# A change to a kernel

A Trainium2 kernel in Tile. Each change is traced through the code before it is run; then its result is given, and at the end why.

## The inputs

From the reference program:

~~~python
D_MODEL = 1024
BATCH = 1
SEQ = 256
DEPTH = 4
N_MIXERS = 3
D_FF = 4 * D_MODEL
RMS_EPS = 1e-6
Q_BLOCK = 128
N_BUCKETS = 32
MAX_DISTANCE = 128
N_BIAS_HEADS = 16
A_HEADS = 16
A_HEAD_DIM = 64
IDX_HEADS = 8
IDX_DIM = 64
TOPK_MAX = 256
A_IN = A_HEADS * A_HEAD_DIM + 2 * A_HEAD_DIM + IDX_HEADS * IDX_DIM + IDX_DIM + IDX_HEADS
B_HEADS = 16
B_KV_HEADS = 4
B_HEAD_DIM = 64
WINDOW = 128
B_IN = (B_HEADS + 2 * B_KV_HEADS) * B_HEAD_DIM
C_HEADS = 16
C_Q_RANK = 256
C_KV_RANK = 128
C_NOPE = 64
C_ROPE = 32
C_V = 64
C_QK = C_NOPE + C_ROPE
C_IN = C_Q_RANK + C_KV_RANK + C_ROPE
ROPE_THETA = 10000.0
N_A = (DEPTH + 2) // 3
N_B = (DEPTH + 1) // 3
N_C = DEPTH // 3
kernel_name = "hybrid_dsa_swa_mla_trunk"
_drawn_inputs = setup_inputs
def setup_inputs(seed: int = 0) -> dict:
    key = jax.random.key(seed)
    ks = jax.random.split(key, 24)
    f32 = jnp.float32
    def w(k, shape, fan_in):
        return jax.random.normal(k, shape, f32) * fan_in ** -0.5
    def gain(k, shape):
        return 1.0 + 0.02 * jax.random.normal(k, shape, f32)
    x = jax.random.normal(ks[0], (BATCH, SEQ, D_MODEL), f32)
    start = jax.random.randint(ks[1], (BATCH, 1), 0, 1024, dtype=jnp.int32)
    positions = start + jnp.arange(SEQ, dtype=jnp.int32)[None, :]
    return {
        'x': x,
        'positions': positions,
        'rel_bias': 0.5 * jax.random.normal(ks[2], (N_BUCKETS, N_BIAS_HEADS), f32),
        'norm_mix': gain(ks[3], (DEPTH, D_MODEL)),
        'norm_mlp': gain(ks[4], (DEPTH, D_MODEL)),
        'w_up': w(ks[5], (DEPTH, D_MODEL, D_FF), D_MODEL),
        'w_down': w(ks[6], (DEPTH, D_FF, D_MODEL), D_FF),
        'a_w_in': w(ks[7], (N_A, D_MODEL, A_IN), D_MODEL),
        'a_q_gain': gain(ks[8], (N_A, A_HEAD_DIM)),
        'a_k_gain': gain(ks[9], (N_A, A_HEAD_DIM)),
        'a_w_out': w(ks[10], (N_A, A_HEADS * A_HEAD_DIM, D_MODEL), A_HEADS * A_HEAD_DIM),
        'b_w_in': w(ks[11], (N_B, D_MODEL, B_IN), D_MODEL),
        'b_q_gain': gain(ks[12], (N_B, B_HEAD_DIM)),
        'b_k_gain': gain(ks[13], (N_B, B_HEAD_DIM)),
        'b_sinks': jax.random.normal(ks[14], (N_B, B_HEADS), f32),
        'b_w_out': w(ks[15], (N_B, B_HEADS * B_HEAD_DIM, D_MODEL), B_HEADS * B_HEAD_DIM),
        'c_w_in': w(ks[16], (N_C, D_MODEL, C_IN), D_MODEL),
        'c_q_a_gain': gain(ks[17], (N_C, C_Q_RANK)),
        'c_w_q_b': w(ks[18], (N_C, C_Q_RANK, C_HEADS * C_QK), C_Q_RANK),
        'c_kv_a_gain': gain(ks[19], (N_C, C_KV_RANK)),
        'c_w_kv_b': w(ks[20], (N_C, C_KV_RANK, C_HEADS * (C_NOPE + C_V)), C_KV_RANK),
        'c_q_gain': gain(ks[21], (N_C, C_QK)),
        'c_k_gain': gain(ks[22], (N_C, C_QK)),
        'c_w_out': w(ks[23], (N_C, C_HEADS * C_V, D_MODEL), C_HEADS * C_V),
    }
def setup_inputs(seed=0):
    import zlib
    import numpy as np
    out = dict(_drawn_inputs(seed))
    spreads = {}
    factors = {'a_q_gain': 6.987,
     'a_k_gain': 7.351,
     'b_q_gain': 8.0,
     'b_k_gain': 8.0,
     'c_q_a_gain': 8.0,
     'c_kv_a_gain': 8.0,
     'c_q_gain': 8.0,
     'c_k_gain': 8.0}
    for name, (base, spread) in spreads.items():
        noise = np.random.default_rng([zlib.crc32(name.encode()), seed]).standard_normal(out[name].shape)
        drawn = base * np.exp(spread * noise) if base else spread * noise
        out[name] = __import__('jax').numpy.asarray(drawn.astype(out[name].dtype))
    for name, factor in factors.items():
        out[name] = (out[name] * factor).astype(out[name].dtype)
    return out
~~~

## The kernel

This version passes the check below. Parts that the changes do not touch are left out, as marked.

~~~python
import math
from contextlib import ExitStack
import numpy as np
import concourse.bass as bass
import concourse.tile as tile
from concourse import mybir
F32 = mybir.dt.float32
F32R = mybir.dt.float32r
BF16 = mybir.dt.bfloat16
I32 = mybir.dt.int32
AF = mybir.ActivationFunctionType
ALU = mybir.AluOpType
AX = mybir.AxisListType
PSUM = bass.MemoryType.PSUM
DRAM = bass.MemoryType.DRAM
P = 128
S = 256
D = 1024
KT = 8
FF = 4096
NH = 16
EPS = 1e-6
NEG = -1e30
TAKEN = -3.4e38
TAKEN_T = -3.0e38
LAYERS = (("A", 0), ("B", 0), ("C", 0), ("A", 1))
QB, SQB, WARM = 3, 3, 18
ACT_SET = "natural_log_exp_and_others"
B_PAIRS = [(4 * g + i, 4 * (g + 1) + i) for g in (0, 2) for i in range(4)]
C_ID, C_ONE, C_BLK, C_DUP, C_CAUS, C_BLK2, C_FREQ = 0, 128, 256, 384, 512, 896, 898
C_N = C_FREQ + 16
G_NORM = 0
G_AQ, G_AK, G_BQ, G_BK = 64, 66, 68, 69
G_CQA, G_CKVA, G_CQ, G_CK = 70, 72, 73, 74
# ... lines 35 to 40 stand in the diff
    "C": dict(chain=0.3, soft=0.8, exps=0.75, turn=1.6, copy=1.5, late=6.0, second=3.0, room=2, low="pool"),
    "mlp": dict(chain=0.3, soft=0.8, exps=1.5, turn=0.8, copy=1.0, late=2.0, second=0.0, room=2, low="any"),
}
PIECES, UNIT_US, MARGIN = 4, 5.6, 1.0
# ... lines 45 to 51 stand in the diff
    @staticmethod
    def span(ap):
        t = ap.tensor
        if str(getattr(t, "space", "")).endswith(bass.MemoryType.PSUM):
            return t.name, 0, 1 << 30
        row = ap.ap[0][0]
        lo = ap.offset % row if row else ap.offset
        return t.name, lo, lo + sum(st * (n - 1) for st, n in ap.ap[1:] if st > 0) + 1
    @staticmethod
    def size(ap):
        n = 1
        for k in ap.shape[1:]:
            n *= k
        return n
    def ready(self, aps):
        r = 0.0
        for ap in aps:
            name, lo, hi = self.span(ap)
            for a, b, end, _ in self.wrote.get(name, ()):
                if a < hi and lo < b and end > r:
                    r = end
        return r
    def seed(self, ap, end):
        self.wrote[ap.tensor.name] = [(0, 1 << 30, end, "slot")]
    def last(self, name):
        return max([e for _, _, e, _ in self.wrote.get(name, ())] + list(self.read.get(name, {}).values()) + [0.0])
    def book(self, eng, op, args, kw):
        is_ap = lambda x: hasattr(x, "tensor") and hasattr(x, "ap")
        outs = [kw["out"]] if "out" in kw else [args[0]] if args and is_ap(args[0]) else []
        if is_ap(kw.get("accum_out")):
            outs.append(kw["accum_out"])
        ins = [x for x in list(args) + list(kw.values()) if is_ap(x) and not any(x is o for o in outs)]
        pitch, tail = self.cost(eng, op, args, kw, outs, ins)
        start = self.t[eng]
        for ap in ins:
            name, lo, hi = self.span(ap)
            for a, b, end, e in self.wrote.get(name, ()):
                if a < hi and lo < b:
                    start = max(start, end + (0.06 if e != eng else 0.03) if eng != "pe" or e != "pe" else start)
        for ap in outs:
            name, lo, hi = self.span(ap)
            for a, b, end, e in self.wrote.get(name, ()):
                if a < hi and lo < b and e != eng:
                    start = max(start, end + 0.06)
            for e, end in self.read.get(name, {}).items():
                if e != eng:
                    start = max(start, end + 0.06)
        if eng in self.both:
            big = [x for x in ins if self.size(x) > 1 and not str(getattr(x.tensor, "space", "")).endswith(bass.MemoryType.PSUM)]
            if eng == "pool" or len(big) > 1 or (self.fast(op) and big and not str(getattr(outs[0].tensor, "space", "")).endswith(bass.MemoryType.PSUM)):
                for a, b in self.both["pool" if eng == "dve" else "dve"]:
                    if a <= start < b:
                        start = b
                self.both[eng] = self.both[eng][-7:] + [(start, start + pitch)]
# ... lines 106 to 112 stand in the diff
            r[eng] = max(r.get(eng, 0.0), end)
        for ap in outs:
            name, lo, hi = self.span(ap)
            w = [x for x in self.wrote.get(name, ()) if not (lo <= x[0] and x[1] <= hi)]
            self.wrote[name] = w + [(lo, hi, end, eng)]
    @staticmethod
    def fast(op):
        return op in ("tensor_scalar", "tensor_copy")
    def cost(self, eng, op, args, kw, outs, ins):
        if eng == "sp":
            return 0.1, 0.0
        n = max([self.size(x) for x in outs + ins] or [1])
        if eng == "pe":
            if op == "transpose":
                pitch, half = 0.109, False
            else:
                w, x = args[1], args[2]
                cols, rows = self.size(x), w.shape[0]
                half = rows <= 64 or self.size(w) <= 64
                kind = str(x.dtype)
                if kind.endswith("float32r"):
                    pitch, half = cols / 2400 + 0.0115 + (0.003 if cols > 256 else 0.0), False
                elif kind.endswith("float32"):
                    pitch = 2 * max(0.112 if self.size(w) > 64 else 0.06, cols / 1200 + 0.003)
                else:
                    pitch = cols / 1200
                if half:
                    pitch /= 2
            if half != self.half:
                self.half = half
                pitch += 0.09
            return pitch, 0.16
        src = [x for x in ins if self.size(x) > 1]
        if eng == "dve":
            if op in ("max", "match_replace"):
                return (0.11 if op == "max" else 0.17) + n * 0.00102, 0.07
            if self.fast(op) and not any(str(getattr(x.tensor, "space", "")).endswith(bass.MemoryType.PSUM) for x in outs + ins):
                return 0.1 + n * 0.00052, 0.07
            return 0.1 + (0.035 if n > 64 else 0.0) + n * 0.00102 + (0.09 if "accum_out" in kw else 0.0), 0.07
        if eng == "act":
            return 0.13 + n * 0.00083 + (0.05 if len(ins) > 1 else 0.0) + (0.09 if "accum_out" in kw else 0.0), 0.08
        return 0.2 + n * 0.0021, 0.05
class Engine:
    def __init__(self, real, name, clock):
        self.real, self.name, self.clock = real, name, clock
    def __getattr__(self, op):
        f = getattr(self.real, op)
        def call(*args, **kw):
# ... lines 161 to 173 left out
        self.real, self.bufs, self.clock, self.held = real, bufs, clock, {}
# ... lines 175 to 186 left out
class Net:
    def __init__(self, ctx, tc, a, layers=LAYERS, mlp=True):
        self.ctx, self.tc, self.a = ctx, tc, a
        self.clk = Clock()
        self.nc = Chip(tc.nc, self.clk)
        self.layers, self.mlp_on = layers, mlp
        mk = lambda name, bufs, **kw: Pool(ctx.enter_context(tc.tile_pool(name=name, bufs=bufs, **kw)), bufs, self.clk)
        self.const = mk("const", 1)
        self.act = mk("act", 1)
        self.big = mk("big", 1)
        self.stage = mk("stage", 3)
# ... lines 198 to 202 left out
        self.have, self.waiting, self.chains = set(), {}, {}
        self.banks, self.left, self.stretch = [0.0] * 8, 0.0, 1.0
        self.low, self.w, self.clear = "any", WANTED["mlp"], 0.0
# ... lines 206 to 217 left out
    def pool(self, name, bufs=2):
        net = self
        class Scope:
            def __enter__(s):
                s.cm = net.tc.tile_pool(name=name, bufs=bufs)
                return Pool(s.cm.__enter__(), bufs, net.clk)
# ... lines 224 to 227 left out
    def bank(self, shape, name):
# ... lines 229 to 231 left out
        self.clk.seed(t, self.banks.pop(0))
        return t
    def drop(self, t):
        self.banks.append(self.clk.last(t.tensor.name))
        self.banks.sort()
    @property
    def now(self):
        return self.clk.t["pe"]
    def defer(self, eng, deps, slack, fn, key=None):
        r = self.clk.ready(deps)
        self.n_tasks += 1
        self.later.append((eng, r, r + slack, self.n_tasks, fn, key))
    def run(self, e, eng=None):
        self.later.remove(e)
        if e[0] == "any":
            t = self.clk.t
            if eng is None:
                eng = self.low if e[5][0] == "w" and self.low != "any" else "any"
# ... lines 250 to 254 left out
    def pump(self):
        t = self.clk.t
        while True:
# ... lines 258 to 260 left out
            for e in self.later:
                if e[1] > now or (best is not None and (e[2], e[3]) >= (best[2], best[3])):
                    continue
                if e[0] == "any":
                    low = self.low if e[5][0] == "w" else "any"
                    if low == "pool":
# ... lines 267 to 272 left out
                    elif low == "any" and free["pool"] and t["dve"] > now + 0.5:
# ... lines 274 to 283 left out
    def need(self, key):
        while True:
            e = next((e for e in self.later if e[5] == key), None)
            if e is None:
                return
            self.run(e)
# ... lines 290 to 301 left out
    def ok(self, keys, aps=()):
        return all(k in self.have for k in keys) and self.clk.ready(aps) <= self.now + 0.1
# ... lines 304 to 311 left out
    def until(self, cond, fill=True):
        n = 0
        while True:
# ... lines 315 to 320 left out
            self.clk.t["pe"] += 0.05
            n += 1
            assert n < 4000, "nothing goes on"
    def fill(self, us=None):
        end = self.now + (us or 0)
        while self.queue and (us is None or self.now < end):
            if not self.step() and self.queue:
                self.clk.t["pe"] += 0.05
            self.pump()
    def load(self, limit=1 << 30):
        while self.n_started < min(len(self.seq), limit) and sum(u["low"] < u["n"] for u in self.units) < 3:
            src, n = self.seq[self.n_started]
            st = self.stage.tile([P, n], F32, tag="st", name="st")
            self.units.append({"st": st, "n": n, "done": 0, "low": 0, "hi": None, "id": self.n_started, "piece": n // PIECES})
# ... lines 335 to 340 left out
    def next_unsplit(self):
        return next(((i, u) for i, u in enumerate(self.units) if u["done"] < u["n"]), (None, None))
    def split_due(self):
# ... lines 344 to 347 left out
        if self.clk.ready([u["st"][:, c]]) > self.now:
# ... lines 349 to 351 left out
    def split(self, limit=1 << 30):
# ... lines 353 to 361 left out
        def low(eng):
            e = nc.vector if eng == "dve" else nc.gpsimd
            e.tensor_tensor(u["lo"][:, c], u["st"][:, c], u["hi"][:, c].bitcast(F32), op=ALU.subtract)
            u["low"] = c.stop
            if last:
                self.load(limit)
        self.defer("any", [u["hi"][:, c]], self.w["late"], low, ("w", u["id"]))
    def unit(self):
# ... lines 370 to 373 left out
        self.need(("w", u["id"]))
# ... lines 375 to 381 left out
    def chain(self, tag, key):
        if tag in self.chains and self.chains[tag] != key:
            self.need(self.chains[tag])
        self.chains[tag] = key
    def rsqrt(self, ss, shape, inv_n, tag, key, pool=None, then=None, bank=None):
# ... lines 387 to 391 left out
        def mean():
            self.chain(tag, key)
            nc.vector.tensor_scalar(v, ss, float(inv_n), EPS, op0=ALU.mult, op1=ALU.add)
            self.defer("act", [v], self.w["chain"], guess, key)
        def guess():
            nc.scalar.activation(y, v, AF.Ln)
            nc.scalar.activation(y, y, AF.Exp, scale=-0.5)
            nc.scalar.activation(ss, y, AF.Square)
            self.defer("dve", [ss], self.w["chain"], newton, key)
        def newton():
            nc.vector.scalar_tensor_tensor(ss, ss, -0.5, v, op0=ALU.mult, op1=ALU.mult)
            nc.vector.scalar_tensor_tensor(out, ss, 1.5, y, op0=ALU.add, op1=ALU.mult)
            if then is not None:
                then(out)
            if bank is not None:
                self.drop(bank)
            self.mark(key)
        self.defer("dve", [ss], self.w["chain"], mean, key)
        return out
    def rsqrt_of(self, ss, a2, a, out, shape, inv_n, tag, key, pool=None, bank=True, when="rx2", then=None):
        nc = self.nc
        pool = pool or self.small
        v = pool.tile(shape, F32, tag=tag + "v", name="rs_v", bufs=1)
        y = pool.tile(shape, F32, tag=tag + "y", name="rs_y", bufs=1)
        def mean():
            self.chain(tag, key)
            nc.vector.scalar_tensor_tensor(v, ss, float(inv_n), a2.to_broadcast(shape), op0=ALU.mult, op1=ALU.mult)
            self.defer("act", [v], self.w["chain"], guess, key)
        def guess():
            nc.scalar.activation(y, v, AF.Ln, bias=self.eps)
            nc.scalar.activation(y, y, AF.Exp, scale=-0.5)
            nc.scalar.activation(ss, y, AF.Square)
            for blk in range(2):
                nc.scalar.activation(y[:, blk], y[:, blk], AF.Copy, scale=a[:, blk, :])
            self.defer("dve", [ss, y], self.w["chain"], newton, key)
        def newton():
            nc.vector.scalar_tensor_tensor(ss, v, EPS, ss, op0=ALU.add, op1=ALU.mult)
            nc.vector.tensor_scalar(ss, ss, -0.5, 1.5, op0=ALU.mult, op1=ALU.add)
            nc.vector.tensor_tensor(out, ss, y, op=ALU.mult)
            if bank:
                self.drop(ss)
            if then is not None:
                then()
            self.mark(key)
        self.on(when, lambda: self.defer("dve", [ss, a2], self.w["chain"], mean, key))
    def norm_begin(self, gi):
        self.gi = gi
        self.xs = self.act.tile([P, KT, 2, S], F32R, tag="xs", name="xs")
# ... lines 440 to 446 stand in the diff
        def low():
# ... lines 448 to 458 stand in the diff
        if self.nsq == 1:
            nc.scalar.activation(self.ssq, self.xT[:, c, :], AF.Square)
            return
        n = self.nsq
        self.need(("sqa", n - SQB))
        sq = self.small.tile([P, S], F32, tag="sqt", name="sqt", bufs=SQB)
        nc.scalar.activation(sq, self.xT[:, c, :], AF.Square)
        def add():
            nc.gpsimd.tensor_tensor(self.ssq, self.ssq, sq, op=ALU.add)
            self.nadd += 1
            if self.nadd == KT - 1:
                self.mark("ssq")
        if self.nsq == 2:
            self.nadd = 0
        self.defer("pool", [sq], self.w["copy"], add, ("sqa", n))
    def first_squares(self, b):
        nc = self.nc
        sq = self.bank([P, 2, S], "sq")
        c = 2 * b
        def squares():
            if b == 0:
                nc.scalar.activation(self.ssq, self.xT[:, 0, :], AF.Square)
                nc.scalar.activation(sq[:, 1, :], self.xT[:, 1, :], AF.Square)
            else:
                nc.scalar.activation(sq, self.xT[:, c : c + 2, :], AF.Square)
            self.defer("dve", [sq], self.w["copy"], sums, "ssq")
        def sums():
            for i in range(0 if b else 1, 2):
                nc.vector.tensor_tensor(self.ssq, sq[:, i, :], self.ssq, op=ALU.add)
            self.drop(sq)
            self.nsq += 2
            if self.nsq == KT:
                self.mark("ssq")
            else:
                self.first_squares(b + 1)
        self.defer("act", [self.xT[:, c : c + 2, :]], self.w["late"], squares, "ssq")
    def norm_end(self, wide=True, natural=False):
        nc = self.nc
        self.until(lambda: self.ok(["ssq"], [self.ssq]))
        if natural:
            pn = self.bank([P, 2, 1], "ps_sn")
            for blk in range(2):
                nc.tensor.matmul(pn[:, blk, :], self.ssq[:, blk * P : (blk + 1) * P], self.ones[:, 0:1],
                                 start=True, stop=True, skip_group_check=True)
            self.rx2 = self.small.tile([P, 2, 1], F32, tag="rx2", name="rx2")
            def squared(r):
                def square():
                    nc.scalar.activation(self.rx2, r, AF.Square)
# ... lines 507 to 513 left out
    def residual(self, halves, cs, drop):
        nc = self.nc
        x = self.xT[:, cs[0], :] if len(cs) == 1 else self.xT[:, cs[0] : cs[-1] + 1, :]
        def add():
            for h in halves:
                nc.vector.tensor_tensor(x, x, h, op=ALU.add)
            self.drop(drop)
            if self.gi_next is not None:
                for c in cs:
                    self.norm_chunk(c)
# ... lines 524 to 528 left out
    def chunk(self, c):
        b = c if ("x", c) in [e[5] for e in self.later] else c - c % 2
        if ("xs", c) not in self.have:
            self.need(("x", b))
            self.need(("xs", c))
    def proj_steps(self, out):
        nc = self.nc
        wh, wl = (t.rearrange("p (k c) -> p k c", k=KT) for t in self.unit())
        ps = self.bank([P, 2, S], "ps_u")
        for kt in range(KT):
            self.chunk(kt)
            for hf in range(2):
                cols = slice(hf * P, (hf + 1) * P)
                self.split_mm(ps[:, hf, :], wh[:, kt, cols], wl[:, kt, cols], self.xs[:, kt], kt == 0 and hf == 0, kt == KT - 1)
# ... lines 543 to 550 left out
    def split_mm(self, out, wh, wl, x, first, last):
        for i, (ww, xx) in enumerate(((wh, x[:, 0, :]), (wh, x[:, 1, :]), (wl, x[:, 0, :]))):
# ... lines 553 to 563 left out
        while not all(k in self.have for k in keys):
# ... lines 565 to 588 left out
    def mlp(self, beside=()):
# ... lines 590 to 592 left out
        with self.pool("mlp") as mp:
# ... lines 594 to 596 left out
            def square(t, ps):
# ... lines 598 to 600 left out
                def copies():
                    self.need(("h", t - 3))
# ... lines 603 to 605 left out
                def total():
                    for i in range(2):
                        nc.vector.tensor_tensor(b[:, i, :], ps[i][:, 0, :], b[:, i, :], op=ALU.add)
                        self.drop(ps[i])
                    nc.vector.scalar_tensor_tensor(r, b, 0.0, self.rstd2(), op0=ALU.max, op1=ALU.mult)
                    self.defer("act", [r], self.w["late"], high, ("h", t))
                def high():
                    nc.scalar.activation(ht[:, :, 0, :], r, AF.Square)
                    nc.scalar.activation(b, r, AF.Square)
                    self.defer("dve", [b, ht[:, :, 0, :]], SPARE, low, ("h", t))
                def low():
                    nc.vector.tensor_tensor(ht[:, :, 1, :], b, ht[:, :, 0, :].bitcast(F32), op=ALU.subtract)
                    self.mark(("h", t))
                self.on("rstd", lambda: self.defer("act", [ps[0], ps[1]], self.w["copy"], copies, ("h", t)))
            normed = False
            for t in range(NT):
                wh, wl = (u.rearrange("p (k c) -> p k c", k=KT) for u in self.unit())
                ps = [self.bank([P, 2, S], f"ps_h{i}") for i in range(2)]
                for kt in range(KT):
                    self.chunk(kt)
                    for i in range(2):
                        c = slice(i * P, (i + 1) * P)
                        self.wide_mm(ps[i], wh[:, kt, c], wl[:, kt, c], self.xs[:, kt], kt == 0, kt == KT - 1)
# ... lines 629 to 633 left out
            self.low = "dve" if beside else "any"
            for half in range(2):
# ... lines 636 to 639 left out
                for g in range(6):
                    wh, wl = part(self.unit())
                    for t in (2 * g, 2 * g + 1):
                        self.need(("h", t))
# ... lines 644 to 649 left out
                for t in range(12, NT):
                    self.need(("h", t))
# ... lines 652 to 654 left out
                for i in range(4):
                    c = slice(i * P, (i + 1) * P)
                    for k, (wh, wl) in enumerate(ws):
# ... lines 658 to 661 left out
        self.low, self.w = "any", WANTED["mlp"]
    def attend(self, mp, can, logits, soften, v_of, v_aps, w0=128, ob=8, alone=False, gate=lambda j: ("q", 0)):
# ... lines 664 to 668 left out
        def scores(j):
# ... lines 670 to 675 left out
            def soft(i):
                sign = soften(j, i, ps[i], lg, nm, segs)
                self.drop(ps[i])
# ... lines 679 to 685 left out
            def exps(i, sign):
                for blk, (s0, s1) in enumerate(segs):
# ... lines 688 to 693 left out
            def divide():
                nc.vector.reciprocal(rs, ss)
                for i in range(2):
                    for blk, c in enumerate((slice(0, P), slice(w0, w0 + S))):
                        nc.vector.tensor_scalar(lg[:, i, c], lg[:, i, c], rs[:, i, blk : blk + 1], None, op0=ALU.mult)
                self.clear = self.clk.ready([lg])
                self.mark(("p", j))
            self.on(gate(j), lambda: self.defer("dve", [ps[0]], self.w["soft"], lambda: soft(0), ("p", j)))
        def transposes(j):
            lg = lgs.pop(j)
            pTs[j] = [mp.tile([P, 384], F32, tag="pT", name="pT", bufs=4) for _ in range(2)]
            def copy(i, pt):
                nc.scalar.copy(pTs[j][i], pt)
                self.drop(pt)
                if i:
                    self.mark(("pT", j))
            for i in range(2):
                pt = self.bank([P, 384], "pt")
                for k, c0 in enumerate((0, w0, w0 + 128)):
                    nc.tensor.transpose(pt[:, k * P : (k + 1) * P], lg[:, i, c0 : c0 + P], self.ident)
                self.defer("act", [pt], self.w["turn"], lambda i=i, pt=pt: copy(i, pt), ("pT", j))
        def values(j):
# ... lines 716 to 723 left out
            def low():
                nc.vector.tensor_tensor(hl[:, 1, :], po, hl[:, 0, :].bitcast(F32), op=ALU.subtract)
                self.drop(po)
                self.mark(("ol", j))
            def high():
                nc.scalar.copy(hl[:, 0, :], po)
                self.defer("dve", [hl[:, 0, :], po], self.w["copy"], low, ("ol", j))
            self.defer("act", [po], self.w["copy"], high, ("ol", j))
        acc = None
        ns = nt = nv = 0
        self.stretch, self.low = 2.0, "pool"
        idle = 0
        while nv < 8:
            self.pump()
            room = len(self.banks)
            if nv < nt and room >= 1 and self.ok([("pT", nv)], pTs[nv]) and v_aps(nv) and (nv < ob or ("row", (nv - ob) // 2) in self.have):
                values(nv)
                nv += 1
                if nv in (2, 4, 6):
                    u = nv // 2 - 1
                    if acc is None:
                        self.until(lambda: len(self.banks) >= 4, fill=False)
                        acc = [self.bank([P, 2, S], f"acc{i}") for i in range(4)]
                    self.queue.append(self.row_steps(acc, [done[2 * u], done[2 * u + 1]], u == 0, [("ol", 2 * u), ("ol", 2 * u + 1)], ("row", u)))
            elif nt < ns and nt - nv < 2 and room >= 2 and self.ok([("p", nt)], [lgs[nt]]):
                transposes(nt)
                nt += 1
            elif ns < 8 and ns - nt < 3 and room >= self.w["room"] and can(ns):
                scores(ns)
                ns += 1
            elif self.step():
                idle = 0
                continue
            else:
                self.clk.t["pe"] += 0.05
                idle += 1
                assert idle < 4000, ("attention stands", ns, nt, nv, room)
                continue
            idle = 0
        self.stretch, self.low = 1.0, "any"
        self.fill()
        self.until(lambda: self.ok([("ol", 6), ("ol", 7)]))
        self.finish(acc, [done[6], done[7]])
    def soften_biased(self, i, ps, lg, nm, segs, rq, bias, sink=None):
        nc = self.nc
        w0 = segs[1][0]
        nc.vector.scalar_tensor_tensor(lg[:, i, 0:128], ps[:, 0:128], rq[0][i], bias[0], op0=ALU.mult, op1=ALU.add)
        nc.vector.scalar_tensor_tensor(lg[:, i, w0 : w0 + 256], ps[:, 128:384], rq[1][i], bias[1], op0=ALU.mult, op1=ALU.add)
        if sink is not None:
            nc.gpsimd.tensor_copy(lg[:, i, 128:129], sink)
            nc.gpsimd.tensor_copy(lg[:, i, 385:386], sink)
        if i == 1:
            for blk, (s0, s1) in enumerate(segs):
                nc.vector.tensor_reduce(nm[:, :, blk], lg[:, :, s0:s1], axis=AX.X, op=ALU.max, negate=True)
        return 1.0
    def bias_tables(self, mp):
        nc = self.nc
        self.bias_dram = [None, None]
        def write(i, r):
            self.bias_dram[i] = self.dram.tile([32, NH, 384], F32, name=f"bias_dram{i}")
# ... lines 784 to 800 stand in the diff
        row = NH * 384
        def read(a):
            self.nc.gpsimd.dma_start(self.bias[32 * a : 32 * a + 32],
                                     bass.AP(tensor=src.tensor, offset=src.offset + 127 - 32 * a, ap=[[row - 1, 32], [384, NH], [1, S]]))
        for a in range(4):
            self.put_off("pool", wait * a, lambda a=a: read(a), "bias")
    def q_steps(self, mp, qs, n):
        nc = self.nc
        q = mp.tile([P, 2, S], F32, tag="qT", name="qT", bufs=4)
        sq = mp.tile([P, 2, S], F32, tag="qsq", name="qsq")
        rq = mp.tile([P, 2, 4], F32, tag="rqo", name="rqo", bufs=4)
        qs[n] = (q, rq)
        self.have -= {("q", n), ("rq", n)}
        def out(ps):
            def square():
                self.need(("st", n - 2))
                nc.scalar.activation(sq, ps, AF.Square)
                self.defer("pe", [sq], self.w["late"], stats, ("st", n))
                self.defer("act", [ps], self.w["copy"], copy, ("q", n))
            def copy():
                nc.scalar.copy(q, ps)
                self.drop(ps)
                self.mark(("q", n))
            self.defer("act", [ps], self.w["copy"], square, ("q", n))
        def stats():
            ss = self.bank([P, 2, 4], "ssps")
            for k in range(2):
                for blk in range(2):
                    nc.tensor.matmul(ss[:, blk, 2 * k : 2 * k + 2], sq[:, k, blk * P : (blk + 1) * P], self.blk2,
                                     start=True, stop=True, skip_group_check=True)
            self.rsqrt_of(ss, self.rx2, self.rx, rq, [P, 2, 4], 1.0 / 64, "rq", ("rq", n))
        yield from self.proj_steps(out)
    def head_logits(self, q, k, kT, last=True):
        nc = self.nc
        ps = [self.bank([P, 384], "ps_l") for _ in range(2)]
        for c, t in ((slice(0, P), slice(0, P)), (slice(P, 384), slice(P, S))):
            for i in range(2):
                b = slice(64 * i, 64 * i + 64)
                nc.tensor.matmul(ps[i][:, c], q[b, k, t], kT[b, 0 : c.stop - c.start], start=c.start == 0, stop=last, skip_group_check=True)
        return ps
    def pair_rq(self, qs, j):
        rq, k = qs[j // 2][1], j % 2
        return [[rq[:, blk, 2 * k + i : 2 * k + i + 1] for i in range(2)] for blk in range(2)]
    def pair_ok(self, qs, j, kT):
        n = j // 2
        return n in qs and self.ok(["kT", ("q", n)], [qs[n][0], kT])
    def mixer_a(self, ia):
        nc = self.nc
        with self.pool("mixa") as mp:
# ... lines 850 to 859 left out
                def copy():
                    nc.scalar.copy(ki, ps[:, 1, :])
                    self.mark("ki")
# ... lines 863 to 873 left out
            def qi_out(ps, c):
                def copy():
                    nc.scalar.copy(qi[:, c : c + 2, :], ps)
                    self.drop(ps)
                    self.mark(("qi", c))
# ... lines 879 to 887 left out
            def turned():
                nc.scalar.activation(kiT, pi, AF.Copy, scale=64 ** -0.5)
                self.drop(pi)
                self.mark("kiT")
            self.defer("act", [pi], self.w["chain"], turned, "kiT")
            def weigh():
                nc.vector.scalar_tensor_tensor(wi, pw[:, :, 0:8], 8 ** -0.5, self.rx2.to_broadcast([P, 2, 8]), op0=ALU.mult, op1=ALU.mult)
                self.drop(pw)
# ... lines 896 to 900 left out
            else:
                self.put_off("pool", 0.0, lambda: self.read_bias(0), "bias")
            def keys():
                nc.vector.tensor_tensor(kv, ps[:, 0, :], self.rstd, op=ALU.mult)
                self.drop(ps)
                self.defer("act", [kv], self.w["late"], squares, "kT")
            def squares():
                nc.scalar.activation(ksq, kv[0:64, :], AF.Square)
                self.need("prepare")
                self.defer("pe", [ksq, sel], self.w["late"], products, "kT")
            def products():
# ... lines 912 to 920 left out
                def copy():
                    nc.scalar.copy(v, pv)
                    self.drop(pv)
                    self.mark("v")
                self.defer("act", [pv], self.w["late"], copy, "v")
            self.on("rstd", lambda: self.defer("dve", [ps, self.rstd], self.w["late"], keys, "kT"))
            segs = ((0, 128), (128, 384))
            def add(h, pl):
                nc.scalar.activation(pl, pl, AF.Relu)
                def weighted():
                    self.need("prepare")
                    self.need("rx")
                    self.need("rx2")
                    self.need("wi")
                    if h:
                        self.need(("idx", h - 1))
                    for blk, (s0, s1) in enumerate(segs):
                        nc.vector.scalar_tensor_tensor(sc[:, s0:s1] if h < 7 else pl[:, s0:s1], pl[:, s0:s1], wi[:, blk, h : h + 1], sc[:, s0:s1],
                                                       op0=ALU.mult, op1=ALU.add)
                    if h < 7:
                        self.drop(pl)
# ... lines 942 to 944 left out
            def scaled(pl):
                nc.vector.tensor_tensor(sc[:, 0:128], pl[:, 0:128], self.rstd[:, 0:128], op=ALU.mult)
                nc.vector.tensor_tensor(sc[:, 128:384], pl[:, 128:384], self.rstd, op=ALU.mult)
                self.drop(pl)
                self.defer("dve", [sc], SOON, lambda: top8(0), "mask")
            def top8(rnd):
                for blk, (s0, s1) in enumerate(segs):
                    nc.vector.max(m8[:, blk, :], sc[:, s0:s1])
                for blk, (s0, s1) in enumerate(segs):
# ... lines 954 to 966 left out
            for hp in range(4):
                self.until(lambda: len(self.banks) >= 2 and self.ok(["kiT", ("qi", hp // 2 * 2)], [kiT, qi[:, hp : hp + 1, :]]))
                for i, pl in enumerate(self.head_logits(qi, hp, kiT)):
# ... lines 970 to 975 left out
            self.need("bias")
# ... lines 977 to 980 left out
    def mixer_b(self):
        nc = self.nc
        with self.pool("mixb") as mp:
# ... lines 984 to 991 left out
            def v_out(pv):
                def copy():
                    nc.scalar.copy(vT, pv)
                    self.drop(pv)
                    self.defer("pe", [vT], self.w["late"], turn, "v")
                self.defer("act", [pv], self.w["late"], copy, "v")
            def turn():
# ... lines 999 to 1002 left out
                def scale():
                    for blk in range(2):
                        nc.scalar.activation(v[:, blk], pt[:, blk], AF.Copy, scale=self.rx[:, blk, :])
                    self.drop(pt)
                    self.mark("v")
                self.on("rx", lambda: self.defer("act", [pt, self.rx], self.w["late"], scale, "v"))
# ... lines 1009 to 1012 left out
            def keys():
                nc.vector.tensor_tensor(k, ps, self.rstd2(), op=ALU.mult)
                self.drop(ps)
                self.defer("act", [k], self.w["chain"], squares, "kT")
            ksq = one([P, 2, S], "ksq")
            def squares():
# ... lines 1019 to 1032 left out
    def rope_tables(self):
# ... lines 1034 to 1065 left out
        def function(fn, shift):
            self.need("rope")
# ... lines 1068 to 1074 left out
        def tables(key, col, mul):
            self.need("rope")
            if key == "q":
                self.tc.nc.scalar.preload_act_table_set(ACT_SET)
            for i, (fn, hf) in enumerate((("cos", 0), ("cos", 1), ("sin", 0), ("sin", 1))):
# ... lines 1080 to 1083 left out
    def rope(self, mp, dst, src, tab, blk, nh, eng="gpsimd"):
# ... lines 1085 to 1088 left out
        for i in range(2):
            eng.tensor_tensor(u[i], x, tab[:, None, 2 * i : 2 * i + 2, blk, :].to_broadcast(n), op=ALU.mult)
        eng.tensor_tensor(dst[:, :, 0:16], u[0][:, :, 0, :], u[1][:, :, 1, :], op=ALU.subtract)
        eng.tensor_tensor(dst[:, :, 16:32], u[0][:, :, 1, :], u[1][:, :, 0, :], op=ALU.add)
    def mixer_c(self):
        nc = self.nc
        with self.pool("mixc") as mp:
# ... lines 1096 to 1098 left out
            def square_tile(shape):
                n_sq[0] += 1
                self.need(("sq", n_sq[0] - 3))
# ... lines 1102 to 1115 left out
            def latent(cs, c, n, src, bank):
                left = [len(cs)]
                def high(i):
                    nc.scalar.activation(lat_h[:, i, :], src(i), AF.Copy, scale=self.gains[:, G_CQA + i : G_CQA + i + 1])
                    nc.scalar.activation(lsq[:, i, :], src(i), AF.Square)
                    self.defer("dve", [lat_h[:, i, :], src(i)], self.w["chain"], lambda: low(i), ("lat", i))
# ... lines 1122 to 1124 left out
                def low(i):
                    nc.vector.scalar_tensor_tensor(lat_l[:, i, :], src(i), self.gains[:, G_CQA + i : G_CQA + i + 1],
                                                   lat_h[:, i, :].bitcast(F32), op0=ALU.mult, op1=ALU.subtract)
                    if i == cs[-1]:
                        self.drop(bank)
                    self.mark(("lat", i))
                def sums():
                    pss = self.bank([P, 2, 1], "pss")
                    for blk in range(2):
                        for k, i in enumerate(cs):
# ... lines 1135 to 1137 left out
                for i in cs:
                    self.defer("act", [src(i)], self.w["chain"], lambda i=i: high(i), ("lat", i))
# ... lines 1140 to 1145 left out
            def turn_kr():
# ... lines 1147 to 1149 left out
                def scaled():
                    nc.vector.tensor_tensor(kr0, pkr, self.rx.to_broadcast([P, 2, 32]), op=ALU.mult)
                    self.drop(pkr)
                    self.defer("act", [kr0], self.w["late"], squares, "ksr")
                    self.defer("pool", [kr0], self.w["late"], rotate, "kr")
                def squares():
                    nc.scalar.activation(krs, kr0, AF.Square)
                    self.defer("dve", [krs], self.w["late"], sums, "ksr")
# ... lines 1158 to 1166 left out
            kT = self.big.tile([96, NH, S], F32, tag="big", name="kT")
            qT = {}
            def turn(dst, nat, h0, blk, h, key, scale=None):
# ... lines 1170 to 1173 left out
                def copy():
                    if scale is None:
                        nc.vector.tensor_copy(d, pt)
                    else:
                        nc.scalar.activation(d, pt, AF.Copy, scale=scale)
                    self.drop(pt)
                    self.mark(key)
# ... lines 1181 to 1188 left out
            def keys(u):
# ... lines 1190 to 1202 left out
                def value(blk, p):
                    nc.scalar.activation(v[:, blk, 8 * u : 8 * u + 8, :], p, AF.Copy, scale=rl[1][:, blk, :])
                    self.drop(p)
# ... lines 1206 to 1210 left out
                def scaled(r):
                    nc.vector.tensor_tensor(rkk, r, rl[1].to_broadcast([P, 2, 8]), op=ALU.mult)
                    self.need("kr")
                    for blk in range(2):
                        nc.vector.tensor_tensor(kn[blk][:, :, 0:64], pks[blk], rkk[:, blk, :, None].to_broadcast([P, 8, 64]), op=ALU.mult)
                        self.drop(pks[blk])
# ... lines 1217 to 1222 left out
                for blk in range(2):
                    for g in range(2):
# ... lines 1225 to 1230 left out
                        for i, (x, w) in enumerate(((lat_h, 0), (lat_l, 0), (lat_h, 1))):
# ... lines 1232 to 1241 left out
            def queries(u):
# ... lines 1243 to 1248 left out
                def copy(blk, c0, c1, p):
                    if u and 2 + blk >= QB:
                        for k in (("qn", 0), ("qT", 0, blk + 2 - QB), ("qT", 1, blk + 2 - QB)):
                            self.need(k)
                    qf = qn[blk].rearrange("p h d -> p (h d)")
                    nc.scalar.copy(qf[:, c0:c1], p[:, 0 : c1 - c0])
                    self.drop(p)
                    if c0:
                        self.defer("any", [qn[blk]], self.w["copy"], lambda eng: rotate(blk, eng), ("qn", u))
# ... lines 1258 to 1286 left out
            def soften(j, i, ps, lg, nm, segs):
                for blk, (s0, s1) in enumerate(segs):
# ... lines 1289 to 1297 left out
                    nc.tensor.matmul(ps[:, 128:384], q[:, h % 8, 128:256], kT[:, h, :], start=True, stop=True, skip_group_check=True)
                    pair.append(ps)
                return pair
            def can(j):
                u, g = j // 4, j // 2
                return self.ok([(k, g, b) for k in ("kT", "qT") for b in range(2)],
                               [kT[:, 4 * g : 4 * g + 4, :], qT[u][:, 4 * (g % 2) : 4 * (g % 2) + 4, :]])
            self.ahead = 1
            self.queue += [keys(0), latents(), queries(0), keys(1), queries(1)]
            self.norm_end(wide=False, natural=True)
            while ("lat", 0) not in self.have:
                self.pump()
                if not self.step():
                    self.clk.t["pe"] += 0.05
            qTs = self.act.tile([96, 2, 8, S], F32, tag="xs", name="qT")
            qT[0], qT[1] = qTs[:, 0], qTs[:, 1]
            self.attend(mp, can, logits, soften, lambda j, blk, i: v[:, blk, 2 * j + i, :],
                        lambda j: self.ok([("v", j // 4)], [v[:, :, 8 * (j // 4) : 8 * (j // 4) + 8, :]]), ob=4, alone=True, gate=lambda j: ("nrq", j // 4))
    def setup(self):
        nc, c = self.nc, self.const
        self.tc.nc.scalar.preload_act_table_set(ACT_SET)
        with self.tc.tile_pool(name="warm", bufs=1) as wp:
            warm = wp.tile([P, S], mybir.dt.bfloat16, name="warm")
            nc.vector.memset(warm, 0.0)
            ps = self.bank([P, S], "ps_warm")
            for _ in range(WARM):
                nc.tensor.matmul(ps, warm[:, 0:P], warm, start=True, stop=True, skip_group_check=True)
            self.drop(ps)
        self.clk.t["pe"] = self.clk.t["act"] = 1.5
        self.xT = self.act.tile([P, KT, S], F32, tag="xT", name="xT")
        self.gains = c.tile([P, G_N], F32, name="gains")
        cst = c.tile([P, C_N], F32, name="cst")
        self.pos = c.tile([P, 2], I32, name="pos")
        tab = self.big.tile([33, 400], F32, tag="big", name="tab")
        self.onehot, self.rel_bias = tab[:, 0:384], tab[:, 384 : 384 + NH]
        nc.vector.memset(self.rel_bias[32:33], 1.0)
        self.eps = c.tile([P, 1], F32, name="eps")
        self.identb = c.tile([P, P], BF16, name="identb")
        nc.vector.memset(self.eps, EPS)
        nc.sync.dma_start(self.gains, self.a["gains"])
        self.norm_begin(0)
        self.load(1)
        u = self.units[0]
        u["piece"] = 512
        for k in range(4):
            s = slice(k * 512, (k + 1) * 512)
            nc.sync.dma_start(u["st"][:, s], self.seq[0][0][:, s])
            nc.sync.dma_start(self.xT[:, 2 * k : 2 * k + 2], self.a["x"][:, 2 * k : 2 * k + 2])
        self.left = 0.0
# ... lines 1347 to 1360 stand in the diff
        nc.sync.dma_start(self.rel_bias[0:32], self.a["rel_bias"])
        nc.sync.dma_start(self.pos, self.a["pos"])
        self.ident = cst[:, C_ID : C_ID + P]
        self.ones = cst[:, C_ONE : C_ONE + P]
        self.blk = cst[:, C_BLK : C_BLK + P]
        self.dup = cst[0:64, C_DUP : C_DUP + P]
        self.blk2 = cst[:, C_BLK2 : C_BLK2 + 2]
        self.freq = cst[:, C_FREQ : C_FREQ + 16]
        self.amask = cst[:, C_CAUS : C_CAUS + 384]
    def build(self):
        self.bias_dram = self.bias = None
        self.setup()
        n = len(self.layers)
        kinds = [k for k, _ in self.layers]
        if not self.mlp_on and "C" in kinds:
            for f in self.rope_tables():
                f()
        for i, (kind, idx) in enumerate(self.layers):
            last = i == n - 1
            self.gi_next = 2 * i + 1 if self.mlp_on else (None if last else 2 * i + 2)
            self.w = WANTED[kind]
            self.low = self.w["low"]
            if kind == "A":
                self.mixer_a(idx)
            elif kind == "B":
                self.need("bias")
                self.mixer_b()
            else:
                self.mixer_c()
            self.low, self.w = "any", WANTED["mlp"]
            if self.mlp_on:
                self.gi_next = None if last else 2 * i + 2
                beside = []
                if i + 1 < n and kinds[i + 1] == "B":
                    self.put_off("pool", 15.0, lambda: self.read_bias(1, 12.0), "bias")
                if i == 0 and "C" in kinds:
                    beside += self.rope_tables()
                self.mlp(beside)
        self.flush()
def _cols(w, idx):
    out = np.zeros((w.shape[0], len(idx)), w.dtype)
    sel = np.array([i is not None for i in idx])
    out[:, sel] = w[:, [i for i in idx if i is not None]]
    u = len(idx) // 256
    return out.reshape(KT, P, u, 256).transpose(2, 1, 0, 3).reshape(u, P, 2048)
def _rows(w):
    u = w.shape[0] // 256
    return w.reshape(u, 2, P, D).transpose(0, 2, 1, 3).reshape(u, P, 2048)
# ... lines 1409 to 1426 left out
def pack(inp, layers=LAYERS, mlp=True):
# ... lines 1428 to 1430 left out
    for i, (kind, j) in enumerate(layers):
# ... lines 1432 to 1500 left out
~~~

## The check

Each version is built for the chip and then run in the instruction-level simulator with its race detector on. The run must end, and the outputs must be finite and agree with the reference within bounds. A version can fail by a data race, a semaphore race, a deadlock, NaN or inf, wrong values, a read of memory that it has not written, or a refusal by the build. The simulator fills memory that was never written with NaN and refuses most reads of bytes that still belong to an earlier tile. Tile gives a tile its slot at its first write; tiles of one tag take their slots in the order in which the code first writes them, while other ready work may be reordered; a deadlock over slots is found when the kernel is built.

## Change 1, to the kernel above

~~~diff
--- before.py
+++ after.py
@@ -35,6 +35,7 @@
 G_CQR, G_CKR, G_SINK = 75, 107, 139
 G_N = 155
 SOON, SPARE = 0.0, 4.0
+BIAS_AT = 5.0
 WANTED = {
     "A": dict(chain=0.3, soft=0.8, exps=1.5, turn=0.8, copy=1.0, late=2.0, second=0.0, room=2, low="any"),
     "B": dict(chain=0.3, soft=0.8, exps=1.5, turn=0.8, copy=1.0, late=2.0, second=0.0, room=2, low="any"),
@@ -45,7 +46,7 @@
 class Clock:
     def __init__(self):
         self.t = {"pe": 0.0, "act": 0.0, "dve": 0.0, "pool": 0.0, "sp": 0.0}
-        self.dma = 0.0
+        self.dma, self.rate = 0.0, 240e3
         self.wrote, self.read = {}, {}
         self.both = {"dve": [], "pool": []}
         self.half = False
@@ -106,7 +107,7 @@
         end = start + pitch + tail
         self.t[eng] = start + pitch
         if eng == "sp":
-            self.dma = max(self.dma, start + 1.6) + self.size(outs[0]) * 512 / 240e3
+            self.dma = max(self.dma, start + 1.6) + self.size(outs[0]) * 512 / self.rate
             self.t[eng], end = start + 0.1, self.dma + 0.4
         for ap in ins:
             r = self.read.setdefault(ap.tensor.name, {})
@@ -440,7 +441,7 @@
         self.ssq = self.small.tile([P, S], F32, tag="ssq", name="ssq", bufs=1)
         self.nsq = 0
         self.have -= {"ssq", "rx", "rx2", "rstd"} | {("xs", c) for c in range(KT)}
-    def norm_chunk(self, c, squares=True):
+    def norm_chunk(self, c, squares=True, dve=False):
         nc = self.nc
         g = self.gains[:, G_NORM + self.gi * KT + c : G_NORM + self.gi * KT + c + 1]
         x, xs = self.xT[:, c, :], self.xs
@@ -448,11 +449,14 @@
             nc.vector.scalar_tensor_tensor(xs[:, c, 1, :], x, g, xs[:, c, 0, :].bitcast(F32), op0=ALU.mult, op1=ALU.subtract)
             self.mark(("xs", c))
         def high():
+            if dve:
+                nc.vector.tensor_scalar(xs[:, c, 0, :], x, g, None, op0=ALU.mult)
+                return low()
             nc.scalar.activation(xs[:, c, 0, :], x, AF.Copy, scale=g)
             self.defer("dve", [xs[:, c, 0, :]], self.w["copy"], low, ("xs", c))
             if squares:
                 self.defer("act", [x], SPARE, lambda: self.norm_square(c), "ssq")
-        self.defer("act", [x], self.w["copy"], high, ("xs", c))
+        self.defer("dve" if dve else "act", [x], self.w["copy"], high, ("xs", c))
     def norm_square(self, c):
         nc = self.nc
         self.nsq += 1
@@ -784,17 +788,23 @@
             nc.gpsimd.dma_start(self.bias_dram[i].rearrange("c h j -> h c j"), r[:, None, :].to_broadcast([NH, 32, 384]))
             if i == 0:
                 self.put_off("pool", 13.0, lambda: self.read_bias(0), "bias")
-        for i, k in enumerate((32, 33)):
+        def table(i, k):
             ps = self.bank([NH, 384], "ps_b")
             nc.tensor.matmul(ps, self.rel_bias[0:k], self.onehot[0:k], start=True, stop=True)
             r = mp.tile([NH, 384], F32, tag=f"byd{i}", name="byd", bufs=1)
-            nc.scalar.copy(r, ps)
-            self.drop(ps)
-            self.put_off("pool", 40.0 * i, lambda i=i, r=r: write(i, r), ("table", i))
+            def copy():
+                nc.scalar.copy(r, ps)
+                self.drop(ps)
+                self.put_off("pool", 30.0 * i, lambda: write(i, r), ("table", i))
+            self.defer("act", [ps], self.w["late"], copy, ("table", i))
+        for i, k in enumerate((32, 33)):
+            self.put_off("pe", BIAS_AT, lambda i=i, k=k: table(i, k), ("tab", i))
     def put_off(self, eng, wait, fn, key):
         self.n_tasks += 1
         self.later.append((eng, self.now + wait, self.now + wait, self.n_tasks, fn, key))
     def read_bias(self, i, wait=0.0):
+        self.need(("tab", 0))
+        self.need(("tab", 1))
         self.need(("table", i))
         self.bias = self.big.tile([P, NH, S], F32, tag="big", name="bias")
         src = self.bias_dram[i][:]
@@ -1347,14 +1357,15 @@
         for k in range(4):
             self.split(1)
             self.norm_chunk(2 * k, squares=False)
-            self.norm_chunk(2 * k + 1, squares=False)
-            for c in (2 * k, 2 * k + 1):
+            self.norm_chunk(2 * k + 1, squares=False, dve=True)
+            for c in (2 * k + 1, 2 * k):
                 self.need(("xs", c))
             if k == 2:
                 self.first_squares(0)
                 e = next(e for e in self.later if e[5] == "ssq")
                 self.run(e)
         self.need(("w", 0))
+        self.clk.rate = 380e3
         self.load(2)
         nc.sync.dma_start(cst, self.a["cst"])
         nc.sync.dma_start(self.onehot, self.a["onehot"])
~~~

### Trace

1. Inventory, in diff order.
 - `BIAS_AT = 5.0`: a new module constant.
 - `Clock.rate`: the build-time clock's DMA rate, starting at the old 240e3 and read in `book`.
 - `norm_chunk(..., dve=False)`: an optional path that writes `xs[:, c, 0, :]` on VectorE and calls `low()` at once.
 - `bias_tables`: each table's matmul, bank, `r` tile and copy move into deferred tasks. The matmul task has key `("tab", i)`; the copy has key `("table", i)`. The write delay drops from 40 to 30.
 - `read_bias`: two new `need` calls before the `big` tile.
 - `setup`: odd chunks use `dve=True`, the order of needs is swapped, and the rate becomes 380e3.

2. Clock. Does `rate` reach any instruction? `self.dma = max(...) + self.size(outs[0]) * 512 / self.rate` feeds only predicted times. These choose the order in which deferred work is emitted. Data still flows through Tile's tracked tiles, so a different prediction gives another order and no missing wait. The attribute is set in `__init__` before any `book`, so it always exists.

3. `norm_chunk` with `dve=True`, chunk 1 (k = 0). `defer("dve", [x], ..., high, ("xs", 1))` is queued. `need(("xs", 1))` finds it, and `run` removes it and calls `high`.
 - `nc.vector.tensor_scalar(xs[:, 1, 0, :], x, g, None, op0=ALU.mult)` reads SBUF fp32 [128, 256] with the [128, 1] pointer scalar `g`, and writes the F32R tile. `divide` uses the same call form, and `low` already writes F32R from VectorE.
 - `low` then reads `xs[:, 1, 0, :].bitcast(F32)` and computes x*g - high.
 The value matches the ScalarE Copy with `scale=g`, up to rounding of the high part, which the low part absorbs.

4. Is the adjacent VectorE read-after-write ordered? The Trainium skill's VectorE page says the DRAIN does not make a same-engine read-after-write safe, and that a semaphore does. This kernel writes no semaphores by hand: the read goes through the tracked tile `xs`, as with `ss` between the two instructions in `newton`. Tile records the dependency and places the wait. `x` and `xs` start at partition 0, as does `g`, so no input quadrants differ.

5. Does the early return lose a mark or the squares? `low` calls `self.mark(("xs", c))`. The squares branch is skipped, but the only `dve=True` caller passes `squares=False`. Trips k = 0, 2 and 3 handle chunks (1, 0), (5, 4) and (7, 6). For the even chunk, `need` runs `high`, finds the re-queued `low` under the same key, and runs that too. All eight chunks are marked. At k = 2 `first_squares(0)` reads `xT[:, 0:2, :]`, loaded at k = 0. The `next(...)` for `"ssq"` finds the entry just queued.

6. `bias_tables`, closures. `table(i, k)` binds `i`, `k`, `ps` and `r` as locals. The inner `copy` and `lambda: write(i, r)` therefore see their own values, and the loop lambda binds `i=i, k=k`. Task (0, 32) uses rows 0..31. Task (1, 33) adds row 32, set to 1.0 by `memset` over `rel_bias[32:33]`. The row of `onehot` comes from its DMA in `setup`, issued before either task can exist. So every byte has a writer before the matmul.

7. Bank life. `self.bank([NH, 384], "ps_b")` is 384*4 = 1536 bytes, within one 2 KiB bank. The single matmul has `start=True, stop=True`, and its tile has the bank to itself. Running it between matmuls of another open group clears nothing there, because the PSUM page limits the clear to the output's bank. `copy` is the only reader and `drop(ps)` follows it. `stats` likewise takes a bank from a deferred `pe` task. What `bank` and `pump` do when no bank is free is in omitted lines.

8. The `big` slot. `self.big` has one buffer; `tab` (holding `onehot` and `rel_bias`) and `bias` both use tag `"big"`. Formerly both matmuls were emitted inside `bias_tables`. Could `bias` now be written while a matmul still to be emitted reads `tab`? For `read_bias(0)`: `need(("tab", 0))` and `need(("tab", 1))` run both matmul tasks if still queued, and only then is `self.big.tile` called and its DMA tasks queued. All reads of `tab` therefore precede the first write of `bias` in the code. Tile can release the slot after them, and neither a stale read nor a slot cycle arises.

9. The chain of keys. Suppose `read_bias(0)` is run by `need("bias")`. Its existence means `write(0)` ran, since only `write` with i == 0 queues it in layer 0. `need(("table", 0))` then finds nothing. For `read_bias(1)` in the first MLP: if the copy were pending, `need(("table", 1))` would run it, then find the `write` that it queued under the same key and run that. `bias_dram[1]` is set before use. In the second A layer the `tab` keys are absent and `need` returns immediately.

10. Could `need("bias")` in `mixer_a` find no such key because the chain started later? The chain is 5 us until the matmul, up to 2 us slack for the copy, the write at delay 0, and 13 us until the read is eligible. The `"bias"` key is queued at the write, around 7 us or somewhat later. Before `need("bias")`, mixer A emits projections and the index heads. One unit of `proj_steps` is 8*2*3 = 48 matmuls of 256 columns at about 0.118 us, hence 5.6 us, and A has seven or so units. The key exists long before, unless the omitted `pump` starves `pe` tasks.

11. Pool lifetime of `r`. `r` lives in `mp`, which is `mixa`. Write 1 now falls at about 5 + 2 + 30 = 37 us, against 40 before, so it does not move towards the closing of the scope. Tags `byd0` and `byd1` hold one tile each, so neither reuses a slot. Any end-of-scope need is in omitted lines.

12. Weighing. The riskiest new access is the deferred read of `tab` against the one-buffer `big` slot. It closes on `self.need(("tab", 0))` and `self.need(("tab", 1))`, placed ahead of `self.bias = self.big.tile(...)`. What remains is bank availability for a forced matmul and a changed emission order under the new rate, neither of which shows a failure in the printed lines. The forecast is that this version passes.

Verdict before the run: it passes the check (chance of passing: 84 in 100).

### Result

The version passed the check.

## Why change 1 passed

A near version deadlocked:

~~~text
DeadlockException: Deadlock detected!
Tile st_555 (needed by I-556, InstDMACopy from kernel.py::162) is waiting for a slot of tag 'st' (without tag= or offset=, a tile's tag is its name) of pool 'stage' (bufs=3); all of that tag's slots are held by st_248, st_344, st_454.
Tile bias_497 (needed by I-498, InstDMACopy from kernel.py::162) is waiting for a slot of tag 'big' of pool 'big' (bufs=1); all of that tag's slots are held by tab_110.
If the tiles on a line above must be live at the same time, raise bufs= for their tag or give some of them another tag.
  line 1505, in kernel: with tile.TileContext(nc) as tc:
~~~

From that version to this one:

~~~diff
--- before.py
+++ after.py
@@ -799,9 +799,11 @@
             self.defer("act", [ps], self.w["late"], copy, ("table", i))
         for i, k in enumerate((32, 33)):
-            self.put_off("pe", BIAS_AT + 20.0 * i, lambda i=i, k=k: table(i, k), ("table", i))
+            self.put_off("pe", BIAS_AT, lambda i=i, k=k: table(i, k), ("tab", i))
     def put_off(self, eng, wait, fn, key):
         self.n_tasks += 1
         self.later.append((eng, self.now + wait, self.now + wait, self.n_tasks, fn, key))
     def read_bias(self, i, wait=0.0):
+        self.need(("tab", 0))
+        self.need(("tab", 1))
         self.need(("table", i))
         self.bias = self.big.tile([P, NH, S], F32, tag="big", name="bias")
~~~

The weak point is the `big` pool, whose single buffer holds `tab` (`onehot` and `rel_bias`) and later `bias`. The change defers both table matmuls, which read `tab`. In the near version `read_bias` asked only for `("table", i)`, and the second matmul was put off to `BIAS_AT + 20.0 * i`, which is 25. The first write queues `read_bias(0)` after 13 more, so `bias` could come ahead of that last reader of `tab` in the code.

The message agrees: `bias_497` waits for the `big` slot held by `tab_110`. The other half of the cycle is likely this: the `bias` DMA blocks the GpSimd queue, low-part subtractions behind it cannot release the `st` slots (`st_555` waits), and PE never reaches the second table matmul.

Here `self.need(("tab", 0))` and `self.need(("tab", 1))` stand before `self.big.tile(...)`, so both matmuls precede the first write of `bias` whatever the modelled times. The common `BIAS_AT` also brings the second matmul forward; which edit alone would suffice is not run. The deciding rule comes from the check's text and the message: a slot is given at first write, in code order. Before the change both matmuls were emitted directly in `bias_tables`.

On a chip. No chip run of this version is shown, and a pass in the simulator leaves that open.

The trace in hindsight. Step 8 decided it: it asked whether `bias` could be written while a pending matmul still reads `tab`, and closed that on the two new `need` calls. The near run confirms this as the real hazard. Step 5 leaves trip k = 1 with chunks (3, 2) out of its list; that trip takes the same path, so its count of eight stands. Recounted: 48 matmuls at about 0.118 us give about 5.7 us against `UNIT_US` 5.6, and 1736 input columns give seven units. Steps 7, 10 and 11 left bank shortage, the body of `pump` and the end of the scope to omitted lines; the pass settles these for the simulated build. Step 9 also leans on the omitted condition before the `else` that queues `read_bias(0)`.

To carry over. When a read of a tile in a one-buffer tag is moved into a deferred task, check that every such task is forced out before the code first writes the next tile of that tag; a modelled delay alone does not ensure it.
